# A change to a kernel

A Trainium2 kernel in raw Bass. Each change is traced through the code before it is run; then its result is given, and at the end why.

## The inputs

From the reference program:

~~~python
D_MODEL = 1024
BATCH = 1
SEQ = 256
DEPTH = 2
DEC_BATCH = 8
DEC_SEQ = 4
PAST_LEN = 1024
PAGE_SIZE = 128
HEAD_DIM = 64
ROT_DIM = HEAD_DIM // 4
ROPE_THETA = 500000.0
EPS = 1e-6
BLK = 128
NEG = -1e30
H_A = 8
Q_LORA = 384
KV_LORA = 256
NOPE_A = 64
ROPE_A = 32
V_A = 64
MLA_SCALE = (NOPE_A + ROPE_A) ** -0.5
H_B = 8
DIL_PATTERNS = ((128, 1), (512, 4), (2048, 16))
B_WINDOW = 2048
H_C = 16
KV_C = 4
C_WINDOW = 128
F_DENSE = 2816
N_EXPERTS = 8
TOP_K = 2
F_EXPERT = 3584
N_AB = (DEPTH + 1) // 2
N_C = DEPTH // 2
OFF_KV = Q_LORA
OFF_KR = Q_LORA + KV_LORA
OFF_B = Q_LORA + KV_LORA + ROPE_A
D_IN_AB = OFF_B + 3 * H_B * HEAD_DIM
D_CAT_AB = H_A * V_A + H_B * HEAD_DIM
D_QKV_C = (H_C + 2 * KV_C) * HEAD_DIM
kernel_name = 'hybrid_mla_dilated_swa_sink_moe_step'
F32 = jnp.float32
~~~

The reference program's inputs, by name, type and shape:

~~~text
x_prompt: float32 [1, 256, 1024]
x_sample: float32 [8, 4, 1024]
c_prompt: float32 [1, 1024]
c_sample: float32 [8, 1024]
cache_mla_ckv: float32 [1, 80, 128, 256]
cache_mla_krope: float32 [1, 80, 128, 32]
cache_b_k: float32 [1, 8, 1024, 8, 64]
cache_b_v: float32 [1, 8, 1024, 8, 64]
cache_c_k: float32 [1, 8, 128, 4, 64]
cache_c_v: float32 [1, 8, 128, 4, 64]
page_table: int32 [8, 8]
w_ada: float32 [2, 1024, 6144]
b_ada: float32 [2, 6144]
g_pre_mix: float32 [2, 1024]
g_post_mix: float32 [2, 1024]
g_pre_ffn: float32 [2, 1024]
g_post_ffn: float32 [2, 1024]
w_in_ab: float32 [1, 1024, 2208]
g_q_a: float32 [1, 384]
w_q_b: float32 [1, 384, 768]
g_kv_a: float32 [1, 256]
w_kv_b: float32 [1, 256, 8, 128]
w_out_ab: float32 [1, 1024, 1024]
w_ffd_in: float32 [1, 1024, 5632]
w_ffd_out: float32 [1, 2816, 1024]
w_qkv_c: float32 [1, 1024, 1536]
sinks_c: float32 [1, 16]
w_out_c: float32 [1, 1024, 1024]
w_router: float32 [1, 1024, 8]
b_router: float32 [1, 8]
w_moe_in: float32 [1, 8, 1024, 7168]
w_moe_out: float32 [1, 8, 3584, 1024]
~~~

## The kernel

This version passes the check below. Parts that the changes do not touch are left out, as marked.

~~~python
from contextlib import ExitStack
import numpy as np
import concourse.bass as bass
from concourse import mybir
F32 = mybir.dt.float32
I32 = mybir.dt.int32
U32 = mybir.dt.uint32
ALU = mybir.AluOpType
ACT = mybir.ActivationFunctionType
AX_X = mybir.AxisListType.X
D, P, KD = 1024, 128, 8
NTP, NB, TS = 256, 8, 4
NS = NB * TS
NT = NTP + NS
TILES = [(0, 128), (128, 128), (256, 32)]
# ... lines 16 to 19 left out
FD, NE, FE = 2816, 8, 3584
NFD, NFE = FD // P, FE // P
# ... lines 22 to 26 left out
MLA_SCALE = float(NOPE + RA) ** -0.5
HD_SCALE = float(HD) ** -0.5
EPS, NEG = 1e-6, -1e30
THETA = 500000.0
NARROW, EXTRA = 64, 16
# ... lines 32 to 37 stand in the diff
NMSLOT = 7
MIX = 14336
TAIL = NMSLOT * SLOT
BCOLS = 5 * 128
C_ID, C_ONE, C_UP, C_IC, C_I8 = 0, 128, 256, 384, 384 + PICK
C_RA = C_I8 + 8
C_RB = C_RA + 3 * 64
C_CM = C_RB + 3 * 32
C_EPS = C_CM + 128
NCST = C_EPS + 1
M_A, M_B, M_C, M_SB, M_NA, M_NB = 0, 384, 768, 1152, 1152 + BCOLS, 1152 + BCOLS + 256
# ... lines 49 to 90 left out
GROUPS = ("B", "A", "B", "A")
# ... lines 92 to 126 left out
    at, slot, before, arrived, total = {}, {}, {}, {}, [0] * NSLOT
    holds = [None] * NSLOT
    for n, (kind, j, dmas) in enumerate(plan):
        i = n if n < NSLOT else min(range(NSLOT), key=lambda i: done[holds[i]])
        before[n] = None if n < NSLOT else at[holds[i]]
# ... lines 132 to 145 left out
def build(nc, t_in, t_out):
    plan, at, slot, before, arrived = ring_plan()
# ... lines 148 to 155 left out
    with ctx:
        def sb(name, shape, dt=F32):
            return ctx.enter_context(nc.sbuf_tensor(name, shape, dt))
        def sem(name):
            return ctx.enter_context(nc.semaphore(name))
# ... lines 161 to 163 left out
        xT = sb("xT", [P, KD, NT])
        work = sb("work", [P, 3 * KD * NT])
        z = sb("z", [P, 6624])
        o_or_q = sb("o_or_q", [P, KD * NT])
# ... lines 168 to 170 left out
        coef = sb("coef", [P, 4, KD, 9])
        cst = sb("cst", [P, NCST])
# ... lines 173 to 185 left out
        ss = sb("ss", [P, 3, 6])
        hT = work[:, 0:2304].rearrange("p (k n) -> p k n", k=KD)
        fT = work[:, 2304:4608].rearrange("p (k n) -> p k n", k=KD)
        sq = work[:, 4608:6912].rearrange("p (k n) -> p k n", k=KD)
# ... lines 190 to 240 left out
        def wslot(c):
            n = slots[c % NMSLOT]
            return big[:, n * SLOT:n * SLOT + SLOT]
        act_a = z[:, 0:FCH * 256].rearrange("p (j n) -> p j n", j=FCH)
# ... lines 245 to 259 stand in the diff
        E_BANK = ((0, 1, 2, 1), (3, 1, 2, 1))
        G_BANK = (0, 1, 2)
# ... lines 262 to 265 left out
        gate = rt[:, 84:96].rearrange("p (t n) -> p t n", t=3)
        oh = rt[:, 96:144].rearrange("p (w t n) -> p w t n", w=2, t=3)
        mask = rt[:, 144:168].rearrange("p (t n) -> p t n", t=3)
        gates = rt[:, 168:195].rearrange("p (n t) -> p n t", t=3)
        posm = rt[:, 195:222].rearrange("p (n t) -> p n t", t=3)
        cur = rt[:, 222:228].rearrange("p (w t) -> p w t", w=2)
# ... lines 272 to 274 left out
        passes_i = rt[:, 267:268].bitcast(I32)
        silu_d = z[:, 22 * NT:23 * NT]
        ps = ctx.enter_context(nc.psum_tensor("ps", [P, 8 * 512], F32))
        def bank(i, n=512, at_=0, rows=P):
            return ps[0:rows, 512 * i + at_:512 * i + at_ + n]
        ident = cst[:, C_ID:C_ID + 128]
# ... lines 281 to 288 left out
        sq_done, sq_added, stat_done, std_done = sem("squares_done"), sem("squares_added"), sem("sums_done"), sem("std_done")
        h_part, h_done, x_upd = sem("h_before_shift"), sem("h_done"), sem("x_updated")
# ... lines 291 to 308 left out
        y_tp, y_cp, s_out = sem("y_transposed"), sem("y_copied"), sem("stored")
        s_out0 = sem("stored_layer0")
        s_out1 = sem("stored_layer1")
        chain_v = sem("vector_chain")
        htok_tp, htok_cp, lg_done, lg_cp = sem("htok_transposed"), sem("htok_copied"), sem("logits_done"), sem("logits_copied")
        ge_done, msk_done, pos_done, pass_rdy = sem("gate_exp_done"), sem("route_masks_done"), sem("positions_done"), sem("passes_ready")
        e_gu, e_si, e_act = sem("e_gate_up_done"), sem("e_silu_done"), sem("e_act_done")
# ... lines 316 to 328 stand in the diff
        s_tp, s_pcA, s_pcV = sem("group_probs_transposed"), sem("group_probsT_copied_act"), sem("group_probsT_copied_vec")
        s_pv, s_o, s_oc = sem("group_values_used"), sem("group_rows_done"), sem("group_rows_copied")
# ... lines 331 to 376 left out
            return copy(kcT_c[:, i, :, :], bank(b, 256).rearrange("p (j n) -> p j n", j=2))
        def copy_fill(copy, s, i, f, n):
# ... lines 379 to 384 stand in the diff
        for kind, j, _n in plan:
            g = j // 3
            used.append({
# ... lines 388 to 397 left out
        def _(sp):
# ... lines 399 to 415 left out
            def put(kind, j):
# ... lines 417 to 421 left out
                if kind == "in_ab":
                    c0, w = ((0, 384), (384, 288), (672, 512), (1184, 512), (1696, 512))[j]
# ... lines 424 to 478 left out
            def expert_loads(it, e):
# ... lines 480 to 495 left out
                for q in range(FCH):
# ... lines 497 to 499 left out
                    else:
                        sp.wait_ge(e_g, FCH * it + (j + 1))
                    put_out(q)
            def pass_body(it0):
                with sp.Fori(0, NE) as e:
                    expert_loads(it0 + e, e)
# ... lines 506 to 509 left out
            sp.wait_ge(pass_rdy, 1)
            npass = sp.value_load(passes_i[0:1, :], min_val=1, max_val=MAXPASS)
# ... lines 512 to 517 stand in the diff
            gp.dma_start(ptab[:, :], t_in["page_table"].rearrange("b g -> (b g)").rearrange("(a n) -> a n", a=1)).then_inc(s_pt, 16)
            gp.dma_start(gqkv[:, 0:QL], t_in["g_q_a"].broadcast_to([P, QL])).then_inc(s_ld, 16)
            gp.dma_start(gqkv[:, QL:QL + KV], t_in["g_kv_a"].broadcast_to([P, KV])).then_inc(s_ld, 16)
            gp.dma_start(sinks[:, :], t_in["sinks_c"].broadcast_to([P, HC])).then_inc(s_ld, 16)
            gp.dma_start(brout[:, :], t_in["b_router"].broadcast_to([P, NE])).then_inc(s_ld, 16)
            with nc.allow_non_contiguous_dma(reason="64 single values"):
                gp.dma_start(sinkr[:, :], t_in["sinks_c"].rearrange("a (h o) -> h a o", o=1).broadcast_to([HC, TS, 1])).then_inc(s_ld, 16)
            gp.dma_start(wrout[:, :, :], t_in["w_router"][0].rearrange("(k p) e -> p k e", p=P)).then_inc(s_ld, 16)
            gp.dma_start(kvb[:, :, :], t_in["w_kv_b"][0].rearrange("(c p) h n -> p c (h n)", p=P)).then_inc(s_ld, 16)
            gp.dma_start(msk, t_in["msk"][:, :]).then_inc(s_ld, 16)
            def store(dst, src, s):
                gp.dma_start(dst, src).then_inc(s, 16)
# ... lines 530 to 543 left out
            for g in range(2):
                if g:
                    gp.wait_ge(k_used, KT_AT[2])
                with gp.Fori(0, 4) as b:
                    for i in range(NPG):
                        page = gp.value_load(ptab[0:1, bass.ds(NPG * b + (4 * NPG * g + i), 1)], min_val=0, max_val=kr.shape[0] - 1)
                        gp.dma_start(krb[:, bass.ds(32 * b + 128 * i, 32)],
                                     kr[bass.ds(page, 1), :, :].rearrange("a s c -> (a s) c")).then_inc(s_kr, 16)
            gp.wait_ge(z_rdy, 11)
            gp.wait_ge(z_cp, 24)
            store(t_out["p_ck"][:, :], z_c[:, 1, 1024:1280], s_out1)
# ... lines 555 to 573 stand in the diff
            def landed(kind, j):
                pe.wait_ge(s_in[slot_of(kind, j)], arrived[at[(kind, j)]])
            def sums(n):
                if n % 2 or n == 0:
                    pe.wait_ge(sq_added, (n + 1) // 2 + 1)
                    mm(bank(7, NT), ones, sq[:, 0, :], start=True, stop=True).then_inc(stat_done, 1)
                    return
                for k in range(KD):
                    pe.wait_ge(sq_done, 8 * n + k + 1)
                    last = mm(bank(7, NT), ones, sq[:, k, :], start=(k == 0), stop=(k == KD - 1))
                last.then_inc(stat_done, 1)
# ... lines 585 to 1038 left out
            for t, (t0, n) in enumerate(TILES):
                for kk in range(2):
                    i = 2 * t + kk
                    if i >= 2:
                        pe.wait_ge(htok_cp, i - 1)
                    for k in range(4):
                        last = tp(bank(4 + i % 2, 128, 128 * k, n), hT[:, 4 * kk + k, t0:t0 + n], ident)
                    last.then_inc(htok_tp, 1)
            pe.wait_ge(msk_done, 1)
            for t in range(3):
                for tt in range(t + 1):
                    last = mm(bank(1, 8, 8 * t), cst[:, C_UP:C_UP + 128] if tt == t else ones, mask[:, tt, :],
                              start=(tt == 0), stop=(tt == t))
# ... lines 1052 to 1074 stand in the diff
                pe.wait_ge(e_act, NFE * it + (4 * j + 5))
                if j:
                    pe.wait_ge(e_tc, FCH * it + j)
# ... lines 1078 to 1080 left out
            def narrow_in(it, j, g, w):
                b = E_BANK[j % 2][0]
                if j >= 2 and g == 0:
                    pe.wait_ge(e_act, NFE * it + (4 * j - 3))
# ... lines 1085 to 1110 left out
            def ffn_in(it, cols):
                for j in range(FCH):
                    w = [wslot(2 * j + g).rearrange("p (k m) -> p k m", k=KD) for g in range(2)]
                    if cols:
                        weights_in(it, 2 * j)
                        weights_in(it, 2 * j + 1)
                        for i in range(4):
                            wide_in(it, j, i, w, cols)
                    else:
# ... lines 1120 to 1128 stand in the diff
                    w = wslot(q).rearrange("p (f m) -> p f m", f=4)
                    for i in range(4):
                        half, m = i // 2, i % 2
                        for d in range(2):
                            last = mm(ps[64 * d:64 * d + 64, 512 * 5:512 * 6], actT[:, q, 128 * m + 64 * half:128 * m + 64 * half + 64],
                                      w[:, i, 512 * d:512 * d + 512], start=(q == 0 and i == 0), stop=(q == FCH - 1 and i == 3))
# ... lines 1135 to 1215 stand in the diff
                        pe.br("first_done")
            def first_pass():
                pe.br_cond(**to_over(tokens_of(0), 0))
                for e in range(NE):
                    with nc.body(f"small{e}", valid_engines=[pe.engine]):
                        if e + 1 < NE:
                            tokens = tokens_of(e + 1)
                            ahead = pe.mark_branch_hint_location()
# ... lines 1224 to 1230 stand in the diff
                            pe.br("first_done").branch_hint(ahead)
                for e in range(NE):
                    with nc.body(f"over{e}", valid_engines=[pe.engine]):
                        hidden_copied(e, 0)
                        pe.br_cond(tokens_of(e) > P, on_true=f"most{e}", on_false=f"full{e}")
                    large(e, P, f"full{e}", f"over{e + 1}")
                for e in range(NE):
                    large(e, CAP, f"most{e}", f"past{e}")
                    if e + 1 < NE:
                        with nc.body(f"past{e}", valid_engines=[pe.engine]):
# ... lines 1241 to 1264 stand in the diff
                return nc.scalar.activation(out, in_, f, **kw)
            def fn_copy(out, in_):
                return fn(out, in_, ACT.Copy)
            def std(n):
                act.wait_ge(stat_done, n + 1)
                fn(rstd[:, :], bank(7, NT), ACT.Sqrt, scale=1.0 / D, bias=cst[:, C_EPS:C_EPS + 1]).then_inc(std_done, 1)
            def add_shift(n, l, w):
                for k in range(KD):
                    act.wait_ge(h_part, 9 * n + k + 2)
                    fn(hT[:, k, 0:NTP], hT[:, k, 0:NTP], ACT.Identity, bias=mod[:, l, 24 * w + k, 0:1]).then_inc(h_done, 1)
# ... lines 1275 to 1300 left out
            for j, w in enumerate((384, 288, 512, 512, 512)):
# ... lines 1302 to 1334 left out
                if j < 2:
                    act.wait_ge(z_cp, nz)
                    for t, (t0, n) in enumerate(TILES):
                        last = fn(ss[0:n, t, 2 + j:3 + j], ss[0:n, t, j:j + 1], ACT.Sqrt, scale=1.0 / (QL, KV)[j],
                                  bias=cst[0:n, C_EPS:C_EPS + 1])
# ... lines 1340 to 1417 left out
            def unit_out(u):
# ... lines 1419 to 1430 left out
                else:
                    for r in range(2):
                        for j in range(2):
                            c0 = 512 * out_bank(u) + 64 * j + 16 * (2 * j + r)
# ... lines 1435 to 1501 left out
            for j in range(3):
                for t, (t0, n) in enumerate(TILES):
# ... lines 1504 to 1520 left out
                    nz += 1
                    if nz - 15 <= NLATE:
# ... lines 1523 to 1528 stand in the diff
            act.wait_ge(s_out1, 4 * 16)
            for t, (t0, n) in enumerate(TILES):
                for kk in range(2):
                    i = 2 * t + kk
                    act.wait_ge(htok_tp, i + 1)
                    fn(htok[t][0:n, 512 * kk:512 * kk + 512], bank(4 + i % 2, 512, 0, n), ACT.Copy).then_inc(htok_cp, 1)
            act.wait_ge(lg_cp, 1)
            fn(gate[:, :, 1:2], gate[:, :, 0:1], ACT.Exp).then_inc(ge_done, 1)
            def gather_copy(idx):
# ... lines 1538 to 1587 stand in the diff
            nv = [0]
            def link(ins):
                nv[0] += 1
                ins.then_inc(chain_v, 1)
                dve.wait_ge(chain_v, nv[0])
            def sample(t, k0=0, k1=KD):
                return t[:, k0:k1, NTP:NT].rearrange("p k (b t) -> p k b t", t=TS)
            def per_batch(t):
                return t[:, :, 1:9].unsqueeze(3).broadcast_to([P, KD, NB, TS])
# ... lines 1597 to 1612 left out
            def add_square(n, k):
# ... lines 1614 to 1616 left out
                ins = V.tensor_tensor(sq[:, 0, :], sq[:, 0, :], sq[:, k, :], ALU.add)
# ... lines 1618 to 1621 left out
            def post_norm(n, m, w):
                g = coef[:, 2 * w + 1, :, :]
                for k in range(KD):
                    if m == 3:
                        dve.wait_ge(sq_done, 8 * n + k + 1)
                    else:
                        dve.wait_ge(f_cp, 8 * m + k + 1)
                    add_square(n, k)
                    V.tensor_scalar(fT[:, k, 0:NTP], fT[:, k, 0:NTP], g[:, k, 0:1], None, ALU.mult)
                    last = V.tensor_tensor(fT[:, k, NTP:NT].rearrange("p (b t) -> p b t", t=TS),
                                           fT[:, k, NTP:NT].rearrange("p (b t) -> p b t", t=TS),
                                           g[:, k, 1:9].unsqueeze(2).broadcast_to([P, NB, TS]), ALU.mult)
                link(last)
                dve.wait_ge(std_done, n + 1)
                link(V.reciprocal(rinv[:, :], rstd[:, :]))
                base = nv[0]
                def scaled(k):
                    nv[0] += 1
                    V.tensor_tensor(fT[:, k, :], fT[:, k, :], rinv[:, :], ALU.mult).then_inc(chain_v, 1)
                scaled(0)
                for k in range(KD):
                    if k + 1 < KD:
                        scaled(k + 1)
                    dve.wait_ge(chain_v, base + k + 1)
                    V.tensor_tensor(xT[:, k, :], xT[:, k, :], fT[:, k, :], ALU.add).then_inc(x_upd, 1)
# ... lines 1647 to 1918 left out
            for p0, p1 in ((NS, 64), (64, P)):
                V.memset(o_or_q[p0:p1, 0:D], 0.0)
            V.memset(oh, 0.0)
# ... lines 1922 to 1930 stand in the diff
            link(last)
            for t, (t0, n) in enumerate(TILES):
# ... lines 1933 to 1945 left out
            link(last)
            V.tensor_tensor(mask, oh[:, 0, :, :], oh[:, 1, :, :], ALU.add).then_inc(msk_done, 1)
            dve.wait_ge(ge_done, 1)
# ... lines 1949 to 1958 stand in the diff
                                        op0=ALU.add, op1=ALU.mult))
            link(V.tensor_scalar(posm[:, 0:NE, :].rearrange("p n t -> p t n"), pm_t, -1.0, None, ALU.add))
            link(V.tensor_reduce(passes, bank(1, 8, 24), AX_X, ALU.max))
            for q in range(1, MAXPASS):
                V.tensor_scalar(cnt[:, q:q + 1], passes, float(CAP * q), None, ALU.is_gt)
            V.memset(cnt[:, MAXPASS:MAXPASS + 1], 1.0)
            link(V.memset(cnt[:, 0:1], 0.0))
# ... lines 1966 to 2039 stand in the diff
        "w_in_ab", "g_q_a", "w_q_b", "g_kv_a", "w_kv_b", "w_out_ab", "w_ffd_in", "w_ffd_out", "w_qkv_c", "sinks_c",
        "w_out_c", "w_router", "b_router", "w_moe_in", "w_moe_out"]
_OUTS = [("y_prompt", (NTP, D), (1, NTP, D)), ("y_sample", (NS, D), (NB, TS, D)),
# ... lines 2043 to 2048 left out
def kernel(**inputs):
# ... lines 2050 to 2052 left out
    arrays, t_in, t_out = {}, {}, {}
    cst, msk = shape_constants()
    for name, a in [(n, inputs[n]) for n in _INS] + [("cst", cst), ("msk", msk)]:
        a = np.ascontiguousarray(a)
        arrays[f"in_{name}"] = a
        t_in[name] = nc.dram_tensor(f"in_{name}", a.shape, mybir.dt.from_np(a.dtype), kind="ExternalInput").ap()
    for name, shape, _ in _OUTS:
        t_out[name] = nc.dram_tensor(f"out_{name}", shape, F32, kind="ExternalOutput").ap()
# ... lines 2061 to 2063 left out
~~~

## The check

Each version is built for the chip and then run in the instruction-level simulator with its race detector on. The run must end, and the outputs must be finite and agree with the reference within bounds. A version can fail by a data race, a semaphore race, a deadlock, NaN or inf, wrong values, a read of memory that it has not written, or a refusal by the build. The simulator fills memory that was never written with NaN and refuses most reads of bytes that still belong to an earlier tile.

## Change 1, to the kernel above

~~~diff
--- before.py
+++ after.py
@@ -32,6 +32,9 @@
 CAP = P + EXTRA
 MAXPASS = -(-NT // CAP)
 PICK = CAP + P
+ROWS = CAP * MAXPASS
+TRASH = (NE + 1) * ROWS
+STORES = 7
 FCH = FE // 512
 SLOT = 4096
 NSLOT = 4
@@ -245,15 +248,26 @@
         act_b = z[:, FCH * 256:FCH * (256 + 3 * CAP)].rearrange("p (j i n) -> p j i n", j=FCH, i=3)
         a_at = FCH * (256 + 3 * CAP)
         actT = z[:, a_at:a_at + FCH * 256].rearrange("p (j n) -> p j n", j=FCH)
-        oeT = z[:, a_at:a_at + KD * CAP].rearrange("p (k n) -> p k n", k=KD)
         tail = big[:, TAIL:NSLOT * SLOT + MIX]
         hsel = tail[:, 0:KD * CAP].rearrange("p (k n) -> p k n", k=KD)
-        putT = [tail[:, KD * CAP:KD * CAP + NT], tail[0:EXTRA, KD * CAP + NT:KD * CAP + 2 * NT]]
+        place_at = KD * CAP
+        dprod = tail[:, place_at:place_at + 48].rearrange("p (w t n) -> p w t n", w=2, t=3)
+        dpos = tail[:, place_at + 48:place_at + 72].rearrange("p (t n) -> p t n", t=3)
+        destf = tail[:, place_at + 72:place_at + 78].rearrange("p (w t) -> p w t", w=2)
+        dest = tail[:, place_at + 80:place_at + 86].bitcast(I32)
+        offf = tail[0:1, place_at + 96:place_at + 136].rearrange("p (w n) -> p w n", w=5)
+        offs = tail[0:1, place_at + 144:place_at + 168].bitcast(I32)
         rt = tail[:, KD * CAP + 2 * NT:2048]
         sil = [gqkv[:, 0:256], gqkv[:, 256:512]]
-        otok = [work[:, 0:512], work[:, 512:1024], work[0:EXTRA, 1024:2048]]
-        rest_rows, rest_put = work[:, 1024:2048], tail[:, KD * CAP + NT:KD * CAP + 2 * NT]
-        gpl = work[:, 2 * D:2 * D + 2]
+        o_half = [work[:, 0:512], work[:, 512:1024]]
+        o_rest = work[:, 1024:1280]
+        zeros = work[:, 2304:3328]
+        xtk = work[:, 2304:3328]
+        post_last = o_or_q[:, D + 3 * PICK:D + 3 * PICK + KD * NS].rearrange("p (k n) -> p k n", k=KD)
+        xtk_rest = work[0:EXTRA, 3328:4352]
+        r_at = [[wslot(0)[:, 2048 * t + 1024 * w:2048 * t + 1024 * w + D] for w in range(2)] for t in range(2)]
+        r_at.append([wslot(1)[:, 1024 * w:1024 * w + D] for w in range(2)])
+        x_last, squares = wslot(1)[0:NS, 2048:3072], wslot(1)[:, 3072:4096]
         cnt_i = work[0:1, 2 * D + 8:2 * D + 16].bitcast(I32)
         htok = [work[:, 4608:4608 + D], work[:, 4608 + D:4608 + 2 * D], o_or_q[:, 0:D]]
         pick = o_or_q[:, D:D + 3 * PICK].rearrange("p (t n) -> p t n", t=3)
@@ -316,13 +330,14 @@
         e_in = [sem(f"expert_weights_in{i}") for i in range(NMSLOT)]
         e_g, e_o = sem("e_gate_weights_used"), sem("e_out_weights_used")
         e_t, e_tc = sem("e_act_turned"), sem("e_act_turned_copied")
-        e_oeA, e_oeV, e_tp = sem("e_outT_copied_act"), sem("e_outT_copied_vec"), sem("e_out_tokens_ready")
+        e_tok, e_st = sem("e_tokens_loaded"), sem("e_rows_stored")
+        s_zero, z_set, s_place = sem("rows_cleared"), sem("zeros_set"), sem("tokens_placed")
+        dest_rdy, off_rdy = sem("places_ready"), sem("store_offsets_ready")
+        s_back = [sem(f"rows_back{t}") for t in range(3)]
+        y_g, y_f, y_q, y_s, y_xs = (sem("y_first_scaled"), sem("y_mixed"), sem("y_squared"), sem("y_std"), sem("y_last_x_copied"))
         e_ocA, e_ocV = sem("e_out_copied_act"), sem("e_out_copied_vec")
-        e_cb, e_add = sem("combine_done"), sem("combine_added")
         e_pick, e_gat, e_gcpA, e_gcpV = sem("pick_ready"), sem("gathered"), sem("gather_copied_act"), sem("gather_copied_vec")
-        e_ptp, e_pcp = sem("put_transposed"), sem("put_copied")
         chain_e = sem("vector_chain_experts")
-        rest_zero = sem("rest_rows_cleared")
         k_used, s_kr = sem("key_tile_used"), sem("rope_keys_loaded")
         s_new, s_ncp = sem("new_token_scores_done"), sem("new_token_scores_copied")
         s_mx, s_ex, s_rl = sem("group_max_done"), sem("group_exp_done"), sem("group_sum_inverted")
@@ -379,6 +394,7 @@
             kb = kbuf[(KT_AT[s] + i) % 2]
             w = 128 if GROUPS[s] == "A" and f == 2 else 512
             return copy(kb[:, 512 * f:512 * f + w], bank(5 + n % 3, w))
+        rows = nc.dram_tensor("expert_rows", (TRASH + 96 * 2, D), F32, kind="Internal").ap()
         block = ctx.enter_context(nc.Block())
         unit_at = {unit: u for u, unit in enumerate(units)}
         used = []
@@ -512,6 +528,10 @@
             with sp.If(npass > 1):
                 with sp.Fori(1, npass) as p_:
                     pass_body(NE * p_)
+            for t, (t0, n) in enumerate(TILES):
+                sp.wait_ge(y_cp, t + 1)
+                out = t_out["y_prompt"][t0:t0 + n, :] if t < 2 else t_out["y_sample"][:, :]
+                sp.dma_start(out, r_at[t][1][0:n, :]).then_inc(s_out, 16)
         @block.gpsimd
         def _(gp):
             nc.gpsimd.memset(wukT[64:128, :, :], 0.0).then_inc(w_zero, 1)
@@ -555,19 +575,57 @@
             store(t_out["p_cv"][:, :], z_c[:, 1, 1280:1536], s_out1)
             store(t_out["s_ck"][:, :], z_c[0:NS, 2, 1024:1280], s_out1)
             store(t_out["s_cv"][:, :], z_c[0:NS, 2, 1280:1536], s_out1)
-            gp.wait_ge(htok_tp, 6)
-            gp.wait_ge(lg_done, 1)
-            nc.gpsimd.memset(rest_rows, 0.0)
-            nc.gpsimd.memset(rest_put, 0.0).then_inc(rest_zero, 1)
-            for kk in range(2):
-                cols = slice(512 * kk, 512 * kk + 512)
-                gp.wait_ge(y_cp, 3 * kk + 3)
-                for t in range(2):
-                    store(t_out["y_prompt"][128 * t:128 * t + 128, cols], htok[t][:, cols], s_out)
-                store(t_out["y_sample"][:, cols], htok[2][0:NS, cols], s_out)
+            nc.gpsimd.memset(zeros, 0.0).then_inc(z_set, 1)
+            gp.wait_ge(z_set, 1)
+            every = rows.rearrange("(r p) d -> p r d", p=96)
+            for i, m in ((0, 10), (10, 10), (20, 9)):
+                gp.dma_start(every[:, i:i + m, :], zeros[0:96, :].unsqueeze(1).broadcast_to([96, m, D])).then_inc(s_zero, 16)
+            gp.wait_ge(s_zero, 3 * 16)
+            def rows_at(i):
+                return bass.IndirectOffsetOnAxis(ap=i, axis=0)
+            gp.wait_ge(htok_cp, 6)
+            gp.wait_ge(dest_rdy, 1)
+            for t, (t0, n) in enumerate(TILES):
+                for w in range(2):
+                    gp.indirect_dma_start(rows[:, :], rows_at(dest[0:n, 3 * w + t:3 * w + t + 1]), htok[t][0:n, :], None).then_inc(s_place, 16)
+            gp.wait_ge(s_place, 6 * 16)
+            gp.wait_ge(off_rdy, 1)
+            def tokens_in(row):
+                gp.dma_start(xtk, rows[bass.ds(row, P), :]).then_inc(e_tok, 16)
+                gp.dma_start(xtk_rest, rows[bass.ds(row + P, EXTRA), :]).then_inc(e_tok, 16)
+            def rows_out(row, row1, col1, row2):
+                gp.dma_start(rows[bass.ds(row, 64), 0:512], o_half[0][0:64, :]).then_inc(e_st, 16)
+                gp.dma_start(rows[bass.ds(row1, 64), bass.ds(col1, 512)], o_half[0][64:128, :]).then_inc(e_st, 16)
+                gp.dma_start(rows[bass.ds(row2, P), 512:1024], o_half[1]).then_inc(e_st, 16)
+                for c in range(4):
+                    gp.dma_start(rows[bass.ds(row + P, EXTRA), 256 * c:256 * c + 256], o_rest[32 * c:32 * c + EXTRA, :]).then_inc(e_st, 16)
+            def offset(i, most):
+                return gp.value_load(offs[0:1, i:i + 1], min_val=0, max_val=most)
+            for e in range(NE):
+                gp.wait_ge(e_gat, e + 1)
+                tokens_in((e + 1) * ROWS)
+                row1, col1, row2 = offset(e, NE * ROWS - 64), offset(NE + e, 512), offset(2 * NE + e, TRASH)
+                gp.wait_ge(e_ocA, e + 1)
+                gp.wait_ge(e_ocV, e + 1)
+                rows_out(e * ROWS, row1, col1, row2)
+            gp.wait_ge(e_st, 16 * STORES * NE)
+            npass = gp.value_load(passes_i[0:1, :], min_val=1, max_val=MAXPASS)
+            with gp.If(npass > 1):
+                gp.wait_ge(e_gat, NE + 1)
+                tokens_in(CAP)
+                with gp.Fori(0, NE) as e:
+                    gp.wait_ge(e_gat, e + (NE + 2))
+                    tokens_in((e + 1) * ROWS + CAP)
+                    gp.wait_ge(e_ocA, e + (NE + 1))
+                    gp.wait_ge(e_ocV, e + (NE + 1))
+                    rows_out(e * ROWS + CAP, e * ROWS + (CAP + 64), 0, e * ROWS + CAP)
+                gp.wait_ge(e_st, 32 * STORES * NE)
+            for t, (t0, n) in enumerate(TILES):
+                for w in range(2):
+                    gp.indirect_dma_start(r_at[t][w][0:n, :], None, rows[:, :], rows_at(dest[0:n, 3 * w + t:3 * w + t + 1])).then_inc(s_back[t], 16)
             gp.wait_ge(s_out0, 8 * 16)
             gp.wait_ge(s_out1, 4 * 16)
-            gp.wait_ge(s_out, 6 * 16)
+            gp.wait_ge(s_out, 3 * 16)
         @block.tensor
         def _(pe):
             mm, tp = nc.tensor.matmul, nc.tensor.transpose
@@ -1052,23 +1110,20 @@
             for tt in range(3):
                 last = mm(bank(1, 8, 24), ones, mask[:, tt, :], start=(tt == 0), stop=(tt == 2))
             last.then_inc(pos_done, 1)
-            def gather(idx, tokens_ready=False):
+            def gather(idx):
                 pe.wait_ge(e_pick, idx)
                 for k in range(KD):
                     for t, (t0, n) in enumerate(TILES):
                         last = mm(bank(G_BANK[k // 3], CAP, CAP * (k % 3)), htok[t][:, 128 * k:128 * k + 128],
                                   pick[:, t, 0:CAP], start=(t == 0), stop=(t == 2))
-                        if tokens_ready and k == 0 and t == 0:
-                            last.then_inc(e_tp, 1)
                 last.then_inc(e_gat, 1)
-            def turn_choice(it, cols):
-                pe.wait_ge(e_add, NE * it + 2)
-                for b, c0, c in ((5, 0, P), (6, P, EXTRA))[:-(-cols // P)] if cols else ((5, CAP, P),):
-                    for t, (t0, n) in enumerate(TILES):
-                        tp(bank(b, n, t0, c), pick[0:n, t, c0:c0 + c], ident[0:n, 0:n])
-                    for t, (t0, n) in enumerate(TILES):
-                        last = mm(bank(b, 1, 300, c), pick[:, t, c0:c0 + c], cur[:, 1, t:t + 1], start=(t == 0), stop=(t == 2))
-                last.then_inc(e_ptp, 1)
+            def turn_tokens(idx):
+                pe.wait_ge(e_tok, 32 * (idx - 1))
+                for k in range(KD):
+                    tp(bank(k // 4, P, 128 * (k % 4)), xtk[:, 128 * k:128 * k + 128], ident)
+                for k in range(KD):
+                    last = tp(bank(2, EXTRA, EXTRA * k), xtk_rest[:, 128 * k:128 * k + 128], ident[0:EXTRA, 0:EXTRA])
+                last.then_inc(e_gat, 1)
             def weights_in(it, c):
                 pe.wait_ge(e_in[c % NMSLOT], 48 * it + 16 * (c // NMSLOT + 1))
             def act_turn(it, j):
@@ -1120,9 +1175,12 @@
                         for g in range(2):
                             weights_in(it, 2 * j + g)
                             narrow_in(it, j, g, w[g])
-                    if j == 2:
-                        turn_choice(it, cols)
-            def narrow_out(it):
+            def halves_copied(it, again):
+                if again:
+                    pe.wait_ge(e_ocA, it)
+                    pe.wait_ge(e_ocV, it)
+            def narrow_out(it, idx, again):
+                halves_copied(it, again)
                 for q in range(FCH):
                     weights_in(it, 2 * FCH + q)
                     pe.wait_ge(e_tc, FCH * it + (q + 1))
@@ -1135,81 +1193,51 @@
                     last.then_inc(e_o, 1)
                     if q == 0:
                         act_turn(it, FCH - 1)
-            def wide_out(it, cols):
+                    if q == 2:
+                        pe.wait_ge(e_act, NFE * it + (NFE + 4))
+                        turn_tokens(idx)
+            def wide_out(it, idx, again, cols):
                 pe.wait_ge(e_act, NFE * it + (NFE + 4))
+                halves_copied(it, again)
                 for q in range(FCH):
                     weights_in(it, 2 * FCH + q)
                     w = wslot(q).rearrange("p (f m) -> p f m", f=4)
                     for i in range(4):
                         act = act_b[:, q, i - 1, 0:cols] if i else act_a[:, q, 0:cols]
-                        for k in range(KD):
-                            last = mm(bank(5 + k // 3, cols, CAP * (k % 3)), w[:, i, 128 * k:128 * k + 128], act,
-                                      start=(q == 0 and i == 0 and k % 3 == 0), stop=(q == FCH - 1 and i == 3),
-                                      skip_group_check=True)
-                        if q == 0 and i == 0:
+                        first, final = q == 0 and i == 0, q == FCH - 1 and i == 3
+                        for d in range(2):
+                            last = mm(bank(5 + d), act[:, 0:P], w[:, i, 512 * d:512 * d + 512], start=first, stop=final)
+                        if first:
                             last.then_inc(e_t, 1)
+                        for c in range(4 if cols > P else 0):
+                            last = mm(ps[32 * c:32 * c + EXTRA, 512 * 7:512 * 7 + 256], act[:, P:CAP], w[:, i, 256 * c:256 * c + 256],
+                                      start=first, stop=final)
                     last.then_inc(e_o, 1)
-            def out_transposes(it, cols):
-                pe.wait_ge(e_oeA, it + 1)
-                pe.wait_ge(e_oeV, it + 1)
-                for k in range(KD):
-                    last = tp(bank(5 + k // 4, 128, 128 * (k % 4)), oeT[:, k, 0:P], ident)
-                for k in range(KD if cols > P else 0):
-                    last = tp(bank(3 + k // 4, 128, 128 * (k % 4), EXTRA), oeT[:, k, P:CAP], ident)
-                last.then_inc(e_tp, 1)
-            def combine(it, cols):
-                pe.wait_ge(e_ocA, it + 1)
-                pe.wait_ge(e_ocV, it + 1)
-                for i, k in enumerate((0, 4, 1, 5, 2, 6, 3, 7)):
-                    if i >= 3:
-                        pe.wait_ge(e_add, NE * it + i)
-                    out = bank((5, 6, 7)[i % 3], NT)
-                    d = k // 4
-                    c0 = 128 * (k % 4)
-                    if cols:
-                        last = mm(out, otok[d][:, c0:c0 + 128], putT[0], start=True, stop=cols <= P)
-                        if cols > P:
-                            last = mm(out, rest_rows[:, 128 * k:128 * k + 128], rest_put, start=False, stop=True)
-                    else:
-                        last = mm(out, otok[0][64 * d:64 * d + 64, c0:c0 + 128], putT[0][64 * d:64 * d + 64, :], start=True, stop=True)
-                    last.then_inc(e_cb, 1)
-            def body(it, p_, cols):
+                    if q == 2:
+                        turn_tokens(idx)
+            def body(it, p_, cols, again=True):
                 ffn_in(it, cols)
-                pe.wait_ge(e_pcp, it + 1)
                 if cols:
-                    wide_out(it, cols)
+                    wide_out(it, it + p_ + 2, again, cols)
                 else:
-                    narrow_out(it)
-                gather(it + p_ + 2, not cols)
-                if cols:
-                    out_transposes(it, cols)
-                combine(it, cols)
+                    narrow_out(it, it + p_ + 2, again)
             def tokens_of(e):
                 return pe.value_load(cnt_i[0:1, bass.ds(e, 1)], min_val=0, max_val=NT)
             def hidden_copied(it, p_):
                 pe.wait_ge(e_gcpA, it + p_ + 1)
                 pe.wait_ge(e_gcpV, it + p_ + 1)
-            def expert(it, e, p_):
-                hidden_copied(it, p_)
-                tokens = tokens_of(e)
-                with pe.If(tokens > p_ * CAP + NARROW):
-                    with pe.If(tokens <= p_ * CAP + P):
-                        body(it, p_, P)
-                    with pe.Else():
-                        body(it, p_, CAP)
-                with pe.Else():
-                    body(it, p_, 0)
             def to_over(tokens, e):
                 return dict(cond=tokens > NARROW, on_true=f"over{e}", on_false=f"small{e}")
-            def pass_body(it0, p_):
+            def second_pass():
                 with pe.Fori(0, NE) as e:
-                    expert(it0 + e, e, p_)
+                    hidden_copied(NE + e, 1)
+                    body(NE + e, 1, CAP)
             def large(e, cols, name, next_large):
                 with nc.body(name, valid_engines=[pe.engine]):
                     if e + 1 < NE:
                         tokens = tokens_of(e + 1)
                         ahead = pe.mark_branch_hint_location()
-                    body(e, 0, cols)
+                    body(e, 0, cols, e > 0)
                     if e + 1 < NE:
                         pe.br_cond(tokens <= NARROW, on_true=f"small{e + 1}", on_false=next_large).branch_hint(ahead)
                     else:
@@ -1224,7 +1252,7 @@
                         else:
                             ahead = pe.mark_branch_hint_location()
                         hidden_copied(e, 0)
-                        body(e, 0, 0)
+                        body(e, 0, 0, e > 0)
                         if e + 1 < NE:
                             pe.br_cond(**to_over(tokens, e + 1)).branch_hint(ahead)
                         else:
@@ -1241,24 +1269,34 @@
                             pe.br(f"over{e + 1}")
                 nc.switch_bb("first_done")
             pe.wait_ge(pass_rdy, 1)
-            pe.wait_ge(rest_zero, 1)
             gather(1)
             first_pass()
             npass = pe.value_load(passes_i[0:1, :], min_val=1, max_val=MAXPASS)
             with pe.If(npass > 1):
-                with pe.Fori(1, npass) as p_:
-                    pe.wait_ge(e_gcpA, 9 * p_)
-                    pe.wait_ge(e_gcpV, 9 * p_)
-                    gather(9 * p_ + 1)
-                    pass_body(NE * p_, p_)
-            pe.wait_ge(e_add, 64 * npass + 2)
-            sums(7)
-            for kk in range(2):
-                pe.wait_ge(x_upd, 24 + 4 * kk + 4)
-                for t, (t0, n) in enumerate(TILES):
-                    for k in range(4):
-                        last = tp(bank(3 * kk + t, 128, 128 * k, n), xT[:, 4 * kk + k, t0:t0 + n], ident)
-                    last.then_inc(y_tp, 1)
+                pe.wait_ge(e_gcpA, NE + 1)
+                pe.wait_ge(e_gcpV, NE + 1)
+                turn_tokens(NE + 2)
+                second_pass()
+            pe.wait_ge(e_gcpA, (NE + 1) * npass)
+            pe.wait_ge(e_gcpV, (NE + 1) * npass)
+            pe.wait_ge(e_tc, FCH * NE * npass)
+            for t in range(2):
+                for k in range(KD):
+                    last = tp(bank(2 * t + k // 4, 128, 128 * (k % 4)), xT[:, k, 128 * t:128 * t + 128], ident)
+                last.then_inc(y_tp, 1)
+            pe.wait_ge(e_ocA, NE * npass)
+            pe.wait_ge(e_ocV, NE * npass)
+            for k in range(KD):
+                last = tp(bank(4 + k // 4, 128, 128 * (k % 4), NS), xT[:, k, NTP:NT], ident)
+            last.then_inc(y_tp, 1)
+            for k in range(KD):
+                last = mm(bank(6 + k // 4, 128, 128 * (k % 4)), coef[:, 3, k, 0:1].broadcast_to([P, P]), ident, start=True, stop=True)
+            last.then_inc(y_tp, 1)
+            pe.wait_ge(y_xs, 1)
+            pe.wait_ge(off_rdy, 2)
+            for k in range(KD):
+                last = mm(bank(4 + k // 4, 128, 128 * (k % 4), NS), post_last[:, k, :], ident, start=True, stop=True)
+            last.then_inc(y_tp, 1)
         @block.scalar
         def _(act):
             def fn(out, in_, f, **kw):
@@ -1523,6 +1561,7 @@
                         late_copy(20 + nz - 16)
             t_copies(act, fn_copy, True, T_1, len(t_dst))
             attention1()
+            act.wait_ge(s_zero, 3 * 16)
             f_out(2, 5)
             x_squares(2)
             add_shift(3, 1, 1)
@@ -1538,50 +1577,53 @@
                 act.wait_ge(e_gat, idx)
                 fn(hsel[:, 0:3, :], bank(G_BANK[0], 3 * CAP).rearrange("p (k n) -> p k n", k=3), ACT.Copy)
                 fn(hsel[:, 6:8, :], bank(G_BANK[2], 2 * CAP).rearrange("p (k n) -> p k n", k=2), ACT.Copy).then_inc(e_gcpA, 1)
-            def expert(it, p_):
+            def tokens_copy(idx):
+                act.wait_ge(e_gat, idx)
+                fn(hsel[:, 0:4, 0:P], bank(0).rearrange("p (k n) -> p k n", k=4), ACT.Copy).then_inc(e_gcpA, 1)
+            def expert(it, p_, again=True):
                 for j in range(FCH):
-                    if j == 3:
-                        act.wait_ge(e_ptp, it + 1)
-                        for w, c in enumerate((P, EXTRA)):
-                            fn(putT[w], bank(5 + w, NT, 0, c), ACT.Copy)
-                            last = fn(gpl[0:c, w:w + 1], bank(5 + w, 1, 300, c), ACT.Copy)
-                        last.then_inc(e_pcp, 1)
                     for i, b in enumerate(E_BANK[j % 2]):
                         w = CAP if i else 256
                         act.wait_ge(e_gu, NFE * it + (4 * j + i + 1))
                         act.wait_ge(e_act, NFE * it + (4 * j + i + 3))
                         fn(sil[i % 2][:, 0:w], bank(b, w), ACT.Silu).then_inc(e_si, 1)
+                tokens_copy(it + p_ + 2)
                 act.wait_ge(e_o, FCH * it + (FCH + NMSLOT))
-                fn(oeT[:, 0:3, :], bank(5, 3 * CAP).rearrange("p (k n) -> p k n", k=3), ACT.Copy)
-                fn(oeT[:, 6:8, :], bank(7, 2 * CAP).rearrange("p (k n) -> p k n", k=2), ACT.Copy).then_inc(e_oeA, 1)
-                act.wait_ge(e_pcp, it + 1)
-                act.wait_ge(e_tp, it + 1)
-                fn(otok[0], bank(5), ACT.Copy, scale=gpl[:, 0:1])
-                fn(otok[2][:, 0:512], bank(3, 512, 0, EXTRA), ACT.Copy, scale=gpl[0:EXTRA, 1:2]).then_inc(e_ocA, 1)
-                gather_copy(it + p_ + 2)
-            def pass_body(it0, p_):
+                if again:
+                    act.wait_ge(e_st, 16 * STORES * it)
+                fn(o_half[0], bank(5), ACT.Copy)
+                fn(o_rest, bank(7, 256), ACT.Copy).then_inc(e_ocA, 1)
+            def second_pass():
                 with act.Fori(0, NE) as e:
-                    expert(it0 + e, p_)
+                    expert(NE + e, 1)
             def first_pass():
                 for e in range(NE):
-                    expert(e, 0)
+                    expert(e, 0, e > 0)
             gather_copy(1)
             first_pass()
             act.wait_ge(pass_rdy, 1)
             npass = act.value_load(passes_i[0:1, :], min_val=1, max_val=MAXPASS)
             with act.If(npass > 1):
-                with act.Fori(1, npass) as p_:
-                    gather_copy(9 * p_ + 1)
-                    pass_body(NE * p_, p_)
-            act.wait_ge(e_add, 64 * npass + 2)
-            for k in range(KD):
-                fn(sq[:, k, :], fT[:, k, :], ACT.Square).then_inc(sq_done, 1)
-            std(7)
-            for i in range(6):
-                kk, t = i // 3, i % 3
+                tokens_copy(NE + 2)
+                second_pass()
+            act.wait_ge(y_tp, 3)
+            fn(x_last, ps[0:NS, 512 * 4:512 * 6], ACT.Copy).then_inc(y_xs, 1)
+            def first_scaled(t):
                 n = TILES[t][1]
-                act.wait_ge(y_tp, i + 1)
-                fn(htok[t][0:n, 512 * kk:512 * kk + 512], bank(i, 512, 0, n), ACT.Copy).then_inc(y_cp, 1)
+                act.wait_ge(s_back[t], 32)
+                fn(r_at[t][0][0:n, :], r_at[t][0][0:n, :], ACT.Copy, scale=gate[0:n, t, 2:3]).then_inc(y_g, 1)
+            def root(t):
+                n = TILES[t][1]
+                act.wait_ge(y_f, t + 1)
+                fn(squares[0:n, :], r_at[t][0][0:n, :], ACT.Square, accum_out=ss[0:n, t, 0:1]).then_inc(y_q, 1)
+                act.wait_ge(y_q, t + 1)
+                fn(ss[0:n, t, 1:2], ss[0:n, t, 0:1], ACT.Sqrt, scale=1.0 / D, bias=cst[0:n, C_EPS:C_EPS + 1]).then_inc(y_s, 1)
+            first_scaled(0)
+            first_scaled(1)
+            root(0)
+            first_scaled(2)
+            root(1)
+            root(2)
         @block.vector
         def _(dve):
             V = nc.vector
@@ -1922,9 +1964,7 @@
             V.memset(gate, 0.0)
             V.memset(posm, -1.0)
             V.memset(topf, 0.0)
-            V.memset(gates, 0.0).then_inc(e_add, 2)
             V.memset(cnt, 0.0).then_inc(e_act, 4)
-            link(V.memset(fT, 0.0))
             dve.wait_ge(lg_done, 1)
             for t, (t0, n) in enumerate(TILES):
                 last = V.tensor_tensor(logit[0:n, t, :], bank(0, 8, 8 * t, n), brout[0:n, :], ALU.add)
@@ -1949,10 +1989,6 @@
             link(V.tensor_scalar(gate[:, :, 2:3], gate[:, :, 1:2], 1.0, None, ALU.add))
             link(V.reciprocal(gate[:, :, 2:3], gate[:, :, 2:3]))
             link(V.tensor_tensor(gate[:, :, 3:4], gate[:, :, 2:3], gate[:, :, 1:2], ALU.mult))
-            for w in range(2):
-                last = V.tensor_tensor(oh[:, w, :, :], oh[:, w, :, :], gate[:, :, 2 + w:3 + w].broadcast_to([P, 3, NE]), ALU.mult)
-            link(last)
-            link(V.tensor_tensor(gates[:, 0:NE, :].rearrange("p n t -> p t n"), oh[:, 0, :, :], oh[:, 1, :, :], ALU.add))
             dve.wait_ge(msk_done, 1)
             dve.wait_ge(pos_done, 1)
             link(V.scalar_tensor_tensor(out=pm_t, in0=bank(1, 24).rearrange("p (t n) -> p t n", t=3), scalar=1.0, in1=mask,
@@ -1966,74 +2002,93 @@
             link(V.tensor_reduce(passes, cnt[:, 1:MAXPASS + 1], AX_X, ALU.add))
             V.tensor_copy(cnt_i, bank(1, 8, 24, 1))
             V.tensor_copy(passes_i, passes).then_inc(pass_rdy, 1)
-            ne = [0]
-            def elink(ins, base):
-                ne[0] += 1
-                ins.then_inc(chain_e, 1)
-                dve.wait_ge(chain_e, base + ne[0])
-            def choose(e, gathered, turned, base):
-                if gathered is not None:
-                    dve.wait_ge(e_gat, gathered)
-                    dve.wait_ge(e_ptp, turned)
-                V.tensor_copy(cur[:, 0:1, :], posm[:, bass.ds(e, 1), :])
-                elink(V.tensor_copy(cur[:, 1:2, :], gates[:, bass.ds(e, 1), :]), base)
+            def places_read():
+                each = cst[:, C_I8:C_I8 + 8].unsqueeze(1).broadcast_to([P, 3, NE])
+                V.scalar_tensor_tensor(out=dpos, in0=each, scalar=float(ROWS), in1=bank(1, 24).rearrange("p (t n) -> p t n", t=3),
+                                            op0=ALU.mult, op1=ALU.add)
+                link(V.tensor_scalar(offf[:, 0, :], bank(1, 8, 24, 1), float(NARROW), None, ALU.is_gt))
+            def choose_first():
+                link(V.tensor_copy(cur[:, 0:1, :], posm[:, 0:1, :]))
                 for t in range(3):
                     last = V.tensor_scalar(pick[:, t, :], iota_c, cur[:, 0, t:t + 1], None, ALU.is_equal)
                 last.then_inc(e_pick, 1)
+            def places():
+                for w in range(2):
+                    last = V.tensor_tensor(dprod[:, w, :, :], oh[:, w, :, :], dpos, ALU.mult)
+                link(last)
+                link(V.tensor_reduce(destf, dprod, AX_X, ALU.add))
+                V.tensor_copy(dest, destf.rearrange("p w t -> p (w t)")).then_inc(dest_rdy, 1)
+                over, base, row1, col1, row2 = (offf[:, i, :] for i in range(5))
+                link(V.tensor_scalar(base, cst[0:1, C_I8:C_I8 + 8], float(ROWS), None, ALU.mult))
+                V.scalar_tensor_tensor(out=row1, in0=over, scalar=64.0, in1=base, op0=ALU.mult, op1=ALU.add)
+                V.tensor_scalar(col1, over, -512.0, 512.0, ALU.mult, ALU.add)
+                link(V.scalar_tensor_tensor(out=row2, in0=base, scalar=float(-TRASH), in1=over, op0=ALU.add, op1=ALU.mult))
+                link(V.tensor_scalar(row2, row2, float(TRASH), None, ALU.add))
+                V.tensor_copy(offs, offf[:, 2:5, :].rearrange("p w n -> p (w n)")).then_inc(off_rdy, 1)
+                V.tensor_copy(post_last.rearrange("p k (b t) -> p k b t", t=TS), per_batch(coef[:, 3, :, :])).then_inc(off_rdy, 1)
             def gather_copy(idx):
                 dve.wait_ge(e_gat, idx)
                 V.tensor_copy(hsel[:, 3:6, :], bank(G_BANK[1], 3 * CAP).rearrange("p (k n) -> p k n", k=3)).then_inc(e_gcpV, 1)
-            def expert(it, e, p_, base):
+            def tokens_copy(idx):
+                dve.wait_ge(e_gat, idx)
+                V.tensor_copy(hsel[:, 4:8, 0:P], bank(1).rearrange("p (k n) -> p k n", k=4))
+                V.tensor_copy(hsel[:, :, P:CAP], bank(2, KD * EXTRA).rearrange("p (k n) -> p k n", k=KD)).then_inc(e_gcpV, 1)
+            def expert(it, p_, again=True):
                 def turned_copy(j):
                     dve.wait_ge(e_t, FCH * it + (j + 1))
                     V.tensor_copy(actT[:, j, :], bank(4, 256)).then_inc(e_tc, 1)
                 for j in range(FCH):
                     if j:
                         turned_copy(j - 1)
-                    if j == 4:
-                        choose(e + 1, it + p_ + 1, it + 1, base)
                     for i, b in enumerate(E_BANK[j % 2]):
                         w = CAP if i else 256
                         dve.wait_ge(e_si, NFE * it + (4 * j + i + 1))
                         out = act_b[:, j, i - 1, :] if i else act_a[:, j, :]
                         V.tensor_tensor(out, bank(b, w, 256), sil[i % 2][:, 0:w], ALU.mult).then_inc(e_act, 1)
                 turned_copy(FCH - 1)
+                tokens_copy(it + p_ + 2)
                 dve.wait_ge(e_o, FCH * it + (FCH + NMSLOT))
-                V.tensor_copy(oeT[:, 3:6, :], bank(6, 3 * CAP).rearrange("p (k n) -> p k n", k=3)).then_inc(e_oeV, 1)
-                dve.wait_ge(e_pcp, it + 1)
-                dve.wait_ge(e_tp, it + 1)
-                V.tensor_scalar(otok[1], bank(6), gpl[:, 0:1], None, ALU.mult)
-                V.tensor_scalar(otok[2][:, 512:1024], bank(4, 512, 0, EXTRA), gpl[0:EXTRA, 1:2], None, ALU.mult).then_inc(e_ocV, 1)
-                gather_copy(it + p_ + 2)
-                for i, k in enumerate((0, 4, 1, 5, 2, 6, 3, 7)):
-                    dve.wait_ge(e_cb, NE * it + (i + 1))
-                    V.tensor_tensor(fT[:, k, :], bank((5, 6, 7)[i % 3], NT), fT[:, k, :], ALU.add).then_inc(e_add, 1)
-            def pass_body(it0, p_, base):
+                if again:
+                    dve.wait_ge(e_st, 16 * STORES * it)
+                V.tensor_copy(o_half[1], bank(6)).then_inc(e_ocV, 1)
+            def second_pass():
                 with dve.Fori(0, NE) as e:
-                    ne[0] = 0
-                    expert(it0 + e, e, p_, base + e)
-                assert ne[0] == 1
+                    expert(NE + e, 1)
             def first_pass():
                 for e in range(NE):
-                    expert(e, e, 0, 1)
-            ne[0] = 0
-            choose(0, None, None, 0)
+                    expert(e, 0, e > 0)
+            places_read()
+            choose_first()
+            places()
             gather_copy(1)
-            ne[0] = 0
             first_pass()
             dve.wait_ge(pass_rdy, 1)
             npass = dve.value_load(passes_i[0:1, :], min_val=1, max_val=MAXPASS)
             with dve.If(npass > 1):
-                with dve.Fori(1, npass) as p_:
-                    dve.wait_ge(e_pick, 9 * p_)
-                    ne[0] = 0
-                    base = 10 * p_ - 1
-                    elink(V.tensor_scalar(posm[:, :, :], posm[:, :, :], float(-CAP), None, ALU.add), base)
-                    choose(0, 9 * p_, 8 * p_, base)
-                    gather_copy(9 * p_ + 1)
-                    pass_body(NE * p_, p_, 10 * p_ + 1)
-            dve.wait_ge(e_add, 64 * npass + 2)
-            post_norm(7, 3, 1)
+                tokens_copy(NE + 2)
+                second_pass()
+            def mixed(t):
+                n = TILES[t][1]
+                dve.wait_ge(s_back[t], 32)
+                dve.wait_ge(y_g, t + 1)
+                V.scalar_tensor_tensor(out=r_at[t][0][0:n, :], in0=r_at[t][1][0:n, :], scalar=gate[0:n, t, 3:4], in1=r_at[t][0][0:n, :],
+                                       op0=ALU.mult, op1=ALU.add).then_inc(y_f, 1)
+            def normed(t):
+                n = TILES[t][1]
+                f, y = r_at[t][0][0:n, :], r_at[t][1][0:n, :]
+                dve.wait_ge(y_s, t + 1)
+                link(V.reciprocal(ss[0:n, t, 2:3], ss[0:n, t, 1:2]))
+                dve.wait_ge(y_tp, 5 if t == 2 else 4)
+                c = ps[0:n, 512 * 4:512 * 6] if t == 2 else ps[0:n, 512 * 6:512 * 8]
+                link(V.scalar_tensor_tensor(out=f, in0=f, scalar=ss[0:n, t, 2:3], in1=c, op0=ALU.mult, op1=ALU.mult))
+                x = x_last if t == 2 else ps[0:n, 1024 * t:1024 * t + 1024]
+                V.tensor_tensor(y, f, x, ALU.add).then_inc(y_cp, 1)
+            mixed(0)
+            mixed(1)
+            normed(0)
+            mixed(2)
+            normed(1)
+            normed(2)
     return nc
 _INS = ["x_prompt", "x_sample", "c_prompt", "c_sample", "cache_mla_ckv", "cache_mla_krope", "cache_b_k", "cache_b_v",
         "cache_c_k", "cache_c_v", "page_table", "w_ada", "b_ada", "g_pre_mix", "g_post_mix", "g_pre_ffn", "g_post_ffn",
~~~

### Trace

1. Hunks, in order.
   - Constants: ROWS = 144·2 = 288, TRASH = 9·288 = 2592, STORES = 7.
   - Views: `oeT`, `putT`, `otok`, `gpl` go. `dprod`, `dpos`, `destf`, `dest`, `offf`, `offs` arrive in `tail`; `o_half`, `o_rest`, `zeros`, `xtk` in `work`; `post_last` in `o_or_q`; `r_at`, `x_last`, `squares` in weight slots 0 and 1.
   - Semaphores: eight go, fifteen arrive.
   - DRAM: `expert_rows`, 2784 by 1024.
   - SP: three output stores.
   - Pool: clear, scatter, per-expert loads and stores, final gather.
   - PE: `turn_tokens`, row-major output, final transposes.
   - ACT and DVE: `s_zero` wait, `tokens_copy`, `places`, token-major final norm.

2. Space. `place_at` = 1152, the last new view ends at 1152 + 168 = 1320, and `rt` starts at 1728. `post_last` spans o_or_q 1024 + 816 = 1840 to 2096, under 2304. `xtk_rest` ends at 4352, under `htok` at 4608. `o_rest` ends at 1280; `cnt_i` sits at 2056. In slot 1, `r_at[2]` fills 0 to 2048, then `x_last`, then `squares` to 4096. No two live views overlap.

3. Clearing. `every` is 96 by 29 rows; the chunks 10, 10, 9 cover 29. Can `memset(zeros)` hit live `fT` (2304 to 4608)? Pool passes `z_cp, 24` in layer 1, which follows the layer-0 updates, and ACT takes `s_zero, 3 * 16` before `f_out(2, 5)`. Whether attention scratch aliases these columns lies in left-out lines. The Pool memset is fenced from its DMA by `z_set`. The scatter comes after `s_zero`.

4. Places. `posm` comes from (bank + 1)·mask − 1, so bank 1 holds the exclusive position. `dpos` = 288·expert + position. `oh` remains one-hot because the gate multiplication was removed. `destf` is [P, 2, 3], so column 3w+t of `dest` is correct, and only rows 0:n are used, making indices unique, as the Trainium skill's DMA Bandwidth page requires of a scatter. Is bank 1 overwritten too soon? `places_read` links before `choose_first` increments `e_pick`, and `gather(1)` needs that.

5. Offsets. Wide: row1 = base + 64, col1 = 0, row2 = base. Narrow: row1 = base, col1 = 512, row2 = 2592. This matches narrow output, where partitions 64 to 127 hold columns 512 to 1023. The largest row1 is 2016 + 64 = 2080, below 2240. A trash store ends at 2720, below 2784. `off_rdy` reaches 1 with `offs` and 2 with `post_last`, both from DVE in order. `over`, `base` and `row2` are each linked before use.

6. Token loads, pass 1. Pool trip 0 waits `e_gat` 1, loads rows 288 on, and brings `e_tok` to 32; PE at it = 0 uses idx 2 and waits 32. Trip 3 waits 4 and reaches 128; idx 5 waits 128. Trip 7 loads rows 2304 to 2447, cleared and untouched; idx 9 waits 256. Overwriting `xtk` waits for the preceding turn to finish.

7. Pass 2. Pool waits `e_gat` 9 and loads row 144, making 288; `turn_tokens(10)` waits 288. Loop e = 0 waits 10, reaches 320; idx 8+1+2 = 11 waits 320. Loop e = 7 waits 17, loads rows 2448 to 2591; idx 18 waits 544 = 32·17. `hidden_copied(8 + e, 1)` asks for 10 + e, matching the copies.

8. Do the turn's banks 0 to 2 collide with FFN readers? Both output paths wait `e_act, NFE * it + (NFE + 4)` before the turn, so DVE has consumed every gate and up product. Next, ACT copies bank 0, DVE banks 1 and 2; PE re-enters them after `hidden_copied`. `hsel` is overwritten after `e_gat`, which follows all `ffn_in` matmuls in PE order.

9. Output banks. Wide: banks 5 and 6 take [128, 512] each, and bank 7 four 16-row strips at 0, 32, 64, 96, each its own quadrant, so the start flag of one leaves the others' bits alone. TensorE's page allows those starts. A strip accumulates across q with nothing else written there. Narrow leaves banks 6 and 7 stale; the earlier key transposes, which the key copies read through `bank(5 + n % 3, w)`, and sums filled them. Their values go to the trash or to rows 128 to 143, which a small expert never reads back.

10. Reuse of output buffers. STORES: three half stores plus four rest stores = 7. ACT and DVE wait `16 * STORES * it`: 112 at it = 1, 784 at it = 7, 1680 at it = 15. PE waits `e_ocA`, `e_ocV` ≥ it before rewriting banks; at it = 0, bank 5's last reader is `htok_cp`, before ACT's Exp, which DVE awaited before `e_pick`. Do successive trash writes race? Store e+1 follows `e_oc` e+2, itself behind `e_st` for e+1 experts. Closed.

11. Cycle check: PE's turn needs `e_tok`; Pool's load needs the earlier `e_gat` and the earlier expert's `e_oc`; those need `e_o`, which PE raised before. DVE's `turned_copy(6)` gets `e_t` at narrow q = 0 or the first wide pair. Nothing circles. Removed semaphores have no printed waiter left.

12. In-place rows: expert e's output covers rows 288e to 288e+143, whose tokens were read before `e_gat` e+1. Pass 2 tokens begin at +144, untouched by pass 1 stores. Unused rows are zero, so inputs are finite.

13. Final gather. Pool waits `e_st` 896, or 1792 with two passes, before loading `r_at` into slots 0 and 1. Those outputs follow the last `e_o`, so PE has left the weights and SP has no later load. `e_gcpA` totals 9 or 18 = `(NE + 1) * npass`; `e_tc` totals 56·npass.

14. Final PSUM. Prompt transposes use banks 0 to 3, the sample's 4 and 5, the prompt coefficient 6 and 7, all after their old readers. Broadcast `coef` as stationary times identity gives coef[n] on every row. Rewriting banks 4 and 5 waits `y_xs`, so `x_last` is saved. `normed` has one PSUM input per instruction. The reads span two banks, which the Trainium skill's Advanced Engine Details page permits.

15. Norm chain. ACT: scaled 0, scaled 1, root 0, scaled 2, root 1, root 2. DVE: mixed 0, mixed 1, normed 0, mixed 2, normed 1, normed 2. Root 0 needs `y_f` 1, normed 0 needs `y_s` 1, mixed 2 needs `y_g` 3 from scaled 2, which follows root 0. It flows. Squares precede the coefficient multiplication, as `post_norm` did. SP sends tile t on `y_cp` t+1; Pool expects 48.

16. Weighing. No fault was found. Residual risk lies in left-out aliases of `work` during attention and in builder limits on the new DMA forms. The riskiest new access is the Pool clear of `fT` columns, closed by `act.wait_ge(s_zero, 3 * 16)` together with `gp.wait_ge(z_cp, 24)`. The forecast is that the version passes.

Verdict before the run: it passes the check (chance of passing: 77 in 100).

### Result

The version passed the check. It also gave the right result on a Trainium2 chip.

## Why change 1 passed

A near version failed with a data race:

~~~text
PsumBankConflict: PSUM bank conflict (core 0): PE WRITE(ps) and the earlier DVE READ(ps) both use PSUM bank 1, partitions 0-31, and nothing orders them: the earlier instruction is DVE instruction #795 and engine PE is only synchronized with DVE instructions through #794.
[cut]
~~~

From that version to this one (the hunks that bear on the fault; 6 others are left out):

~~~diff
--- before.py
+++ after.py
@@ -2003,4 +2003,9 @@
             V.tensor_copy(cnt_i, bank(1, 8, 24, 1))
             V.tensor_copy(passes_i, passes).then_inc(pass_rdy, 1)
+            def places_read():
+                each = cst[:, C_I8:C_I8 + 8].unsqueeze(1).broadcast_to([P, 3, NE])
+                V.scalar_tensor_tensor(out=dpos, in0=each, scalar=float(ROWS), in1=bank(1, 24).rearrange("p (t n) -> p t n", t=3),
+                                            op0=ALU.mult, op1=ALU.add)
+                link(V.tensor_scalar(offf[:, 0, :], bank(1, 8, 24, 1), float(NARROW), None, ALU.is_gt))
             def choose_first():
                 link(V.tensor_copy(cur[:, 0:1, :], posm[:, 0:1, :]))
@@ -2009,7 +2014,4 @@
                 last.then_inc(e_pick, 1)
             def places():
-                each = cst[:, C_I8:C_I8 + 8].unsqueeze(1).broadcast_to([P, 3, NE])
-                link(V.scalar_tensor_tensor(out=dpos, in0=each, scalar=float(ROWS), in1=bank(1, 24).rearrange("p (t n) -> p t n", t=3),
-                                            op0=ALU.mult, op1=ALU.add))
                 for w in range(2):
                     last = V.tensor_tensor(dprod[:, w, :, :], oh[:, w, :, :], dpos, ALU.mult)
@@ -2018,10 +2020,9 @@
                 V.tensor_copy(dest, destf.rearrange("p w t -> p (w t)")).then_inc(dest_rdy, 1)
                 over, base, row1, col1, row2 = (offf[:, i, :] for i in range(5))
-                V.tensor_scalar(over, bank(1, 8, 24, 1), float(NARROW), None, ALU.is_gt)
                 link(V.tensor_scalar(base, cst[0:1, C_I8:C_I8 + 8], float(ROWS), None, ALU.mult))
                 V.scalar_tensor_tensor(out=row1, in0=over, scalar=64.0, in1=base, op0=ALU.mult, op1=ALU.add)
                 V.tensor_scalar(col1, over, -512.0, 512.0, ALU.mult, ALU.add)
-                link(V.scalar_tensor_tensor(out=row2, in0=base, scalar=float(-NE * ROWS), in1=over, op0=ALU.add, op1=ALU.mult))
-                link(V.tensor_scalar(row2, row2, float(NE * ROWS), None, ALU.add))
+                link(V.scalar_tensor_tensor(out=row2, in0=base, scalar=float(-TRASH), in1=over, op0=ALU.add, op1=ALU.mult))
+                link(V.tensor_scalar(row2, row2, float(TRASH), None, ALU.add))
                 V.tensor_copy(offs, offf[:, 2:5, :].rearrange("p w n -> p (w n)")).then_inc(off_rdy, 1)
                 V.tensor_copy(post_last.rearrange("p k (b t) -> p k b t", t=TS), per_batch(coef[:, 3, :, :])).then_inc(off_rdy, 1)
@@ -2057,4 +2058,5 @@
                 for e in range(NE):
                     expert(e, 0, e > 0)
+            places_read()
             choose_first()
             places()
~~~

The place most easily broken is PSUM bank 1. It holds the routing positions and counts, and `gather(1)` overwrites it, because `G_BANK = (0, 1, 2)` sends k = 3 to 5 there. PE's last wait on DVE before that write is `pe.wait_ge(e_pick, idx)`, met by `last.then_inc(e_pick, 1)` in `choose_first`; the `pass_rdy` wait in front of `gather(1)` is met by an earlier DVE instruction. Every DVE read of bank 1 must therefore stand before that increment.

Here `places_read()` is called before `choose_first()`. Both remaining reads, for `dpos` and `offf[:, 0, :]`, are issued there, and the second is linked. `places()` then works only from SBUF.

In the near version both reads stood in `places()`, after the increment. Its message says that PE writes bank 1 against DVE read #795 and is synchronized only through #794. Likely #794 is the last `pick` instruction and #795 the `dpos` `scalar_tensor_tensor`, the first in the old `places`; the message gives no source line. The old `over` read came later and was equally unordered.

The pair comes from the code and the message. The Trainium skill's PSUM page gives the rule: two engines on one bank and quadrant need a semaphore, whatever the addresses. It states that the hardware raises an error instead of stalling, so the near version's fault could be real on a chip (not run there). This version also ran correctly on the chip.

The trace in hindsight. Step 4 decided it: it asked whether bank 1 is overwritten too soon and closed on "`places_read` links before `choose_first` increments `e_pick`", the ordering that the near version lacked. Step 16 ranked the `fT` clear as riskiest; the near run points to bank 1 instead.

Recounted: 2784 = 96·29, `e_tok` 544 after the second pass, `e_st` 896 and 1792, `post_last` ending at 2096.

Step 3 rested on left-out lines for scratch aliases of `work` and for what `z_cp` 24 implies. Step 16's doubt about builder limits is settled by the build, and the aliasing doubt by the passing check as far as its inputs go.

To carry over. When added code reads a PSUM bank that a later matmul reuses, find the compute instruction whose semaphore increment releases that matmul and check that every read of the bank's old contents on that engine, old or new, is issued before it.
